# A change to a kernel

A Trainium2 kernel in Tile. Each change is traced through the code before it is run; then its result is given, and at the end why.

## The inputs

From the reference program:

~~~python
D_MODEL = 1024
BATCH = 1
SEQ = 256
DEPTH = 2
N_BRANCH = 4
BRANCH_W = D_MODEL // 4
POOL_WINDOWS = (2, 4, 8, 16)
POOL_GW = BRANCH_W // len(POOL_WINDOWS)
CONV_W = 3
DA_HEADS = 4
DA_HEAD_DIM = BRANCH_W // (2 * DA_HEADS)
DA_V_DIM = 2 * DA_HEAD_DIM
ROPE_THETA = 10000.0
Q_BLOCK = 128
SG_CHUNK = 128
SG_GROUPS = 4
SG_GW = BRANCH_W // SG_GROUPS
N_GROUPS = 4
EXPERTS_PER_GROUP = 4
N_EXPERTS = N_GROUPS * EXPERTS_PER_GROUP
TOP_K = 2
EXPERT_HIDDEN = 256
IN_COLS = BRANCH_W + 3 * BRANCH_W + 3 * BRANCH_W + 2 * BRANCH_W + N_BRANCH * D_MODEL
LN_EPS = 1e-5
NEG_INF = -1e30
DEEPNORM_ALPHA = (2 * DEPTH) ** 0.25
DEEPNORM_BETA = (8 * DEPTH) ** -0.25
kernel_name = 'hybrid_gated_pool_conv_diffattn_sgmlp_hmoe'
_drawn_inputs = setup_inputs
def setup_inputs(seed: int = 0) -> dict:
    key = jax.random.key(seed)
    ks = jax.random.split(key, 32)
    f32 = jnp.float32
    L = DEPTH
    def nrm(k, shape, scale):
        return jax.random.normal(k, shape, f32) * scale
    return {
        'x': nrm(ks[0], (BATCH, SEQ, D_MODEL), 1.0),
        'w_in': nrm(ks[1], (L, D_MODEL, IN_COLS), D_MODEL ** -0.5),
        'pool_w': nrm(ks[2], (L, len(POOL_WINDOWS), POOL_GW, POOL_GW), POOL_GW ** -0.5),
        'pool_scale': 1.0 + nrm(ks[3], (L, BRANCH_W), 0.02),
        'conv_w': nrm(ks[4], (L, CONV_W, BRANCH_W), CONV_W ** -0.5),
        'lam_q1': nrm(ks[5], (L, DA_HEAD_DIM), 0.1),
        'lam_k1': nrm(ks[6], (L, DA_HEAD_DIM), 0.1),
        'lam_q2': nrm(ks[7], (L, DA_HEAD_DIM), 0.1),
        'lam_k2': nrm(ks[8], (L, DA_HEAD_DIM), 0.1),
        'subln_g': 1.0 + nrm(ks[9], (L, DA_V_DIM), 0.02),
        'sg_ln_g': 1.0 + nrm(ks[10], (L, BRANCH_W), 0.02),
        'sg_ln_b': nrm(ks[11], (L, BRANCH_W), 0.02),
        'sg_w': nrm(ks[12], (L, SG_GROUPS, SG_CHUNK, SG_CHUNK), SG_CHUNK ** -0.5),
        'sg_b': 1.0 + nrm(ks[13], (L, SG_GROUPS, SG_CHUNK), 0.02),
        'w_branch': nrm(ks[14], (L, N_BRANCH, BRANCH_W, D_MODEL), BRANCH_W ** -0.5),
        'w_o': nrm(ks[15], (L, D_MODEL, D_MODEL), D_MODEL ** -0.5 * DEEPNORM_BETA),
        'ln1_g': 1.0 + nrm(ks[16], (L, D_MODEL), 0.02),
        'ln1_b': nrm(ks[17], (L, D_MODEL), 0.02),
        'w_rg': nrm(ks[18], (L, D_MODEL, N_GROUPS), D_MODEL ** -0.5),
        'b_rg': nrm(ks[19], (L, N_GROUPS), 0.01),
        'w_re': nrm(ks[20], (L, N_GROUPS, D_MODEL, EXPERTS_PER_GROUP), D_MODEL ** -0.5),
        'b_re': nrm(ks[21], (L, N_GROUPS, EXPERTS_PER_GROUP), 0.01),
        'w_gate': nrm(ks[22], (L, N_EXPERTS, D_MODEL, EXPERT_HIDDEN), D_MODEL ** -0.5),
        'w_up': nrm(ks[23], (L, N_EXPERTS, D_MODEL, EXPERT_HIDDEN), D_MODEL ** -0.5),
        'w_down': nrm(ks[24], (L, N_EXPERTS, EXPERT_HIDDEN, D_MODEL), EXPERT_HIDDEN ** -0.5 * DEEPNORM_BETA),
        'ln2_g': 1.0 + nrm(ks[25], (L, D_MODEL), 0.02),
        'ln2_b': nrm(ks[26], (L, D_MODEL), 0.02),
    }
def setup_inputs(seed=0):
    import zlib
    import numpy as np
    out = dict(_drawn_inputs(seed))
    spreads = {}
    factors = {'pool_scale': 8.0,
     'lam_q1': 3.562,
     'lam_k1': 3.184,
     'lam_q2': 3.397,
     'lam_k2': 6.155,
     'subln_g': 7.321,
     'sg_ln_g': 31.405,
     'sg_ln_b': 29.984,
     'sg_b': 21.436,
     'b_rg': 6.313,
     'b_re': 25.624}
    for name, (base, spread) in spreads.items():
        noise = np.random.default_rng([zlib.crc32(name.encode()), seed]).standard_normal(out[name].shape)
        drawn = base * np.exp(spread * noise) if base else spread * noise
        out[name] = __import__('jax').numpy.asarray(drawn.astype(out[name].dtype))
    for name, factor in factors.items():
        out[name] = (out[name] * factor).astype(out[name].dtype)
    return out
~~~

## The kernel

This version passes the check below. Parts that the changes do not touch are left out, as marked.

~~~python
import math
from contextlib import ExitStack, nullcontext
import numpy as np
import concourse.bass as bass
import concourse.tile as tile
from concourse import mybir
from concourse._compat import with_exitstack
F32 = mybir.dt.float32
F32R = mybir.dt.float32r
BF16 = mybir.dt.bfloat16
I32 = mybir.dt.int32
AF = mybir.ActivationFunctionType
OP = mybir.AluOpType
AX = mybir.AxisListType
L = 2
S = 256
D = 1024
P = 128
KD = D // P
ALPHA = (2 * L) ** 0.25
EPS = 1e-5
NU = 81
SCALE = 32 ** -0.5
RAW = 4
SPL = 8
CAP = 64
MORE = 32
NE = 16
NP = NE // 2
CYCLE = RAW + SPL
FIRST = CYCLE + 3
WARM = 10
FIRST_E = 33
C_COS, C_SIN, C_RC, C_IOTA, C_ODD, C_ID, C_REV, C_15 = 0, 256, 512, 544, 800, 802, 930, 934
C_N = 950
W_PS, W_CW, W_SB, W_R, W_WS, W_PW, W_G1, W_B1 = 0, 2, 8, 12, 172, 684, 940, 948
W_N = 956
B_SUB, B_SG, B_SBB, B_R, B_LAM = 0, 256, 512, 768, 788
B_N = 916
def unit_names():
    n = [("p", c) for c in ("u", "vv", "v", "q", "k", "pool", "gb", "gc", "h")]
    for half in range(2):
        for bi, br in enumerate((0, 1, 3, 2)):
            n += [("t", br, half, 0), ("t", br, half, 1)]
            if bi % 2 == 0:
                n.append(("b", br, {0: 1, 3: 2}[br], half))
    n += [("o", kh, half) for kh in range(2) for half in range(2)]
    n += [("g", e, kh) if kh < 2 else ("d", e) for e in range(NE) for kh in range(3)]
    return n
@with_exitstack
def trunk(ctx: ExitStack, tc: tile.TileContext, x, xT, wu, rows, brow, lnp, cst, ut, out):
    nc = tc.nc
    V, A, G, T = nc.vector, nc.scalar, nc.gpsimd, nc.tensor
    dp = ctx.enter_context(tc.tile_pool(name="dp", bufs=1, space=bass.MemoryType.DRAM))
    x2d = dp.tile([P, 2, D], F32, name="x2d")
    cp = ctx.enter_context(tc.tile_pool(name="cp", bufs=1))
    raw_p = ctx.enter_context(tc.tile_pool(name="raw", bufs=RAW))
    sp_p = ctx.enter_context(tc.tile_pool(name="sp", bufs=SPL))
    mp = ctx.enter_context(tc.tile_pool(name="mp", bufs=1))
    big = ctx.enter_context(tc.tile_pool(name="big", bufs=1))
    sm = ctx.enter_context(tc.tile_pool(name="sm", bufs=2))
    ps_mm = ctx.enter_context(tc.tile_pool(name="ps_mm", bufs=4, space=bass.MemoryType.PSUM))
    ps_dn = ctx.enter_context(tc.tile_pool(name="ps_dn", bufs=2, space=bass.MemoryType.PSUM))
    ps_sm = ctx.enter_context(tc.tile_pool(name="ps_sm", bufs=2, space=bass.MemoryType.PSUM))
    uid = [0]
    def nm(s):
        uid[0] += 1
        return f"{s}{uid[0]}"
    def f32(ap):
        return ap.bitcast(F32)
    def split(src, hi, lo, eng=V):
        A.copy(hi, src)
        eng.tensor_tensor(lo, src, f32(hi), op=OP.subtract)
    def psum():
        return ps_mm.tile([P, 512], F32, tag="mm", name=nm("mm"))
    def psumd():
        return ps_dn.tile([P, 512], F32, tag="dn", name=nm("dn"))
    def psum2():
        return [psumd(), psumd()]
    def psums():
        return ps_sm.tile([P, 512], F32, tag="sm", name=nm("ps"))
    class Unit:
        def __init__(self, l, i, pieces=1, raw=None):
            self.raw = raw if raw is not None else raw_p.tile([P, 2048], F32, tag="raw", name=nm("raw"))
            for q in range(pieces):
                c = slice(q * 2048 // pieces, (q + 1) * 2048 // pieces)
                self.load = nc.sync.dma_start(self.raw[:, c], wu[l * NU + i][:, c])
            self.parts = {}
            self.pool = (0, 1) if l > 0 and i < 3 else (1,) if 3 <= i < 9 else ()
        def quarter(self, q):
            if q % 2 == 0:
                hl = sp_p.tile([P, 2, 1024], F32R, tag="sp", name=nm("sp"))
                self.parts[q // 2] = (hl[:, 0], hl[:, 1])
            c = slice(q % 2 * 512, q % 2 * 512 + 512)
            split(self.raw[:, q * 512:(q + 1) * 512], *(h[:, c] for h in self.parts[q // 2]))
        def half(self, q, eng=None):
            if q not in self.parts:
                eng = eng or (G if q in self.pool else V)
                hl = sp_p.tile([P, 2, 1024], F32R, tag="sp", name=nm("sp"))
                hi, lo = hl[:, 0], hl[:, 1]
                split(self.raw[:, q * 1024:(q + 1) * 1024], hi, lo, eng)
                self.parts[q] = (hi, lo)
            return self.parts[q]
        def views(self, q, k):
            w = 1024 // k
            hi, lo = self.half(q)
            return [(hi[:, i * w:(i + 1) * w], lo[:, i * w:(i + 1) * w]) for i in range(k)]
    def begin():
        xr = raw_p.tile([P, 2048], F32, tag="raw", name=nm("xr"))
        thi = big.tile([P, KD, S], F32R, tag="thi", name=nm("thi"))
        tlo = big.tile([P, KD, S], F32R, tag="tlo", name=nm("tlo"))
# ... lines 112 to 120 left out
    warm = mp.tile([P, 512], BF16, tag="T16b", name="warm")
# ... lines 122 to 127 left out
    cs = cp.tile([P, C_N], F32, name="cs")
    utb = cp.tile([P, 2, P], BF16, name="utb")
# ... lines 130 to 132 left out
    oneb = cp.tile([P, P], BF16, name="oneb")
    G.memset(oneb, 1.0)
    onef = cp.tile([P, P], F32, name="onef")
# ... lines 136 to 144 left out
    identb = cp.tile([P, P], BF16, name="identb")
    G.tensor_copy(identb, ident)
    maskb = utb[:, 1, :]
    idr = cp.tile([P, P], F32R, name="idr")
    G.tensor_copy(idr, ident)
    def rstd_of(var, n, tag):
        v = sm.tile([P, n], F32, tag=tag + "v", name=nm("v"))
        V.tensor_scalar(v, var, EPS, None, op0=OP.add)
        y = sm.tile([P, n], F32, tag=tag + "y", name=nm("y"))
        V.tensor_scalar(y.bitcast(I32), v.bitcast(I32), -0.5, 1597463007.0, op0=OP.mult, op1=OP.add)
        hv = sm.tile([P, n], F32, tag=tag + "hv", name=nm("hv"))
        V.tensor_scalar(hv, v, -0.5, None, op0=OP.mult)
        for _ in range(3):
            a = sm.tile([P, n], F32, tag=tag + "a", name=nm("a"))
# ... lines 159 to 163 left out
            y2 = sm.tile([P, n], F32, tag=tag + "y2", name=nm("y2"))
# ... lines 165 to 167 left out
    def three(ps, pairs, first=True, last=True):
        n = len(pairs) * 3
        i = 0
        for ah, al, bh, bl in pairs:
            for a, b in ((ah, bh), (al, bh), (ah, bl)):
                T.matmul(ps, a, b, start=(first and i == 0), stop=(last and i == n - 1))
                i += 1
    def stats(src, tag, w):
        st = sm.tile([P, len(src), 6], F32, tag=tag + "st", name=nm("st"))
        for i, s_ in enumerate(src):
            V.bn_stats(st[:, i, :], s_)
        mv = sm.tile([P, 2], F32, tag=tag + "mv", name=nm("mv"))
        V.bn_aggr(mv, st)
        return mv, rstd_of(mv[:, 1:2], 1, tag)
    def manual():
        return tc.manual_schedule(engines={mybir.EngineType.PE, mybir.EngineType.Activation, mybir.EngineType.DVE})
    HS = [slice(0, 512), slice(512, 1024)]
    def load_norm(l, i):
        r = []
        for j in range(2):
            r.append(mp.tile([P, D], F32, tag="gate", bufs=2, name=nm("lnp")))
            nc.sync.dma_start(r[j], lnp[l, i + j].partition_broadcast(P))
        return r
    def tr4(src, t, half, ks=range(4)):
        tp = psums()
        for k in ks:
            T.transpose(tp[:, k * P:(k + 1) * P], src[:, t, (half * 4 + k) * P:(half * 4 + k + 1) * P], ident)
        return tp.rearrange("p (k c) -> p k c", k=4)[:, ks[0]:ks[-1] + 1, :]
    def row_to_channels(src, dst, t, half, ks=range(4)):
        A.copy(dst[:, half * 4 + ks[0]:half * 4 + ks[-1] + 1, t * P:(t + 1) * P], tr4(src, t, half, ks))
    def row_to_parts(src, hi, lo, t, half):
        d = (slice(None), slice(half * 4, half * 4 + 4), slice(t * P, (t + 1) * P))
        split(tr4(src, t, half), hi[d], lo[d])
    class Norm:
        def __init__(self, st, mv=None):
            t_ = lambda s_, w=1: sm.tile([P, w], F32, tag="ln" + s_, name=nm("n" + s_))
            self.mv = mv
            if mv is None:
                self.mv = t_("mv", 2)
                V.bn_aggr(self.mv, st)
            self.v, self.y, self.hv, self.nmu, self.a = t_("v"), t_("y"), t_("hv"), t_("nmu"), t_("a")
            V.tensor_scalar(self.v, self.mv[:, 1:2], EPS, None, op0=OP.add)
            V.tensor_scalar(self.y.bitcast(I32), self.v.bitcast(I32), -0.5, 1597463007.0, op0=OP.mult, op1=OP.add)
            V.tensor_scalar(self.hv, self.v, -0.5, None, op0=OP.mult)
            if mv is None:
                V.tensor_scalar(self.nmu, self.mv[:, 0:1], -1.0, None, op0=OP.mult)
        def newton(self):
            V.scalar_tensor_tensor(self.a, self.y, self.hv[:, 0:1], self.y, op0=OP.mult, op1=OP.mult)
            V.scalar_tensor_tensor(self.y, self.a, 1.5, self.y, op0=OP.add, op1=OP.mult)
        def all(self):
            for _ in range(3):
                self.newton()
        def offset(self):
            self.nmr = sm.tile([P, 1], F32, tag="lnnmr", name=nm("nmr"))
            V.tensor_tensor(self.nmr, self.nmu, self.y, op=OP.mult)
        def scale(self, xs, g, src):
            return V.scalar_tensor_tensor(xs, src, self.mv[:, 0:1], g, op0=OP.subtract, op1=OP.mult)
        def shift(self, xs, b):
            return V.scalar_tensor_tensor(xs, xs, self.y[:, 0:1], b, op0=OP.mult, op1=OP.add)
    class Router:
        def __init__(self, nrm, sw, lg, t):
            self.nrm, self.sw, self.lg, self.t = nrm, sw, lg, t
        def new(self, s_, shape, dt=F32):
            return sm.tile([P] + shape, dt, tag="r" + s_, name=nm("r" + s_))
# ... lines 232 to 267 left out
        def both(self):
            self.sel = self.new("sel", [16], BF16)
            V.tensor_tensor(self.sel, *(s_.rearrange("p g e -> p (g e)") for s_ in self.sels), op=OP.add)
        def slot(self, rk):
            self.s16 = self.new("s16", [16])
            V.scalar_tensor_tensor(self.s16, rk, 1.0, self.sel, op0=OP.add, op1=OP.mult)
# ... lines 274 to 304 left out
    def step(gen, n=1):
        for _ in range(n):
            next(gen, None)
    def finish(*gens):
        left = list(gens)
        while left:
            left = [g for g in left if next(g, left) is not left]
    def slots_tile():
        return mp.tile([P, S], F32R, tag="QT", bufs=2, name=nm("QT"))
    def act_tile():
        return mp.tile([P, 256], F32, tag="yc", bufs=2, name=nm("si"))
    def parts_tile():
        return mp.tile([P, 2, 512], F32R, tag="gate", bufs=2, name=nm("yy"))
    def expert_act(ps, gate, si=None):
        si = si or act_tile()
        A.activation(si, ps[:, 0:256], AF.Silu)
        V.scalar_tensor_tensor(si, ps[:, 256:512], gate, si, op0=OP.mult, op1=OP.mult)
        return si
    def parts_of(ps, yy=None):
        yy = parts_tile() if yy is None else yy
        split(ps, yy[:, 0], yy[:, 1])
        return yy
    def tail(l, x_in, mhi, mlo, rw, wg, sw, unit, last):
        tks = [slice(0, P), slice(P, 2 * P)]
        x1 = big.tile([P, 2, D], F32, tag="xtok", name=nm("x1"))
        nc.sync.dma_start(x1, x_in)
        gb1 = load_norm(l, 0)
        rT = big.tile([P, KD, S], F32, tag="acc", name=nm("rT"))
        xh = big.tile([P, 2, D], F32R, tag="thi", name=nm("xh"))
        xl = big.tile([P, 2, D], F32R, tag="tlo", name=nm("xl"))
# ... lines 335 to 340 left out
        feed = [(e, j) for p in range(NP + 1) for e, j in
                ([(2 * p + i, j) for j in range(2) for i in range(2)] if p < NP else [])
                + ([(2 * p - 2 + i, 2) for i in range(2)] if p else [])]
        at = {f_: i for i, f_ in enumerate(feed)}
        us = []
        limit = len(feed) + (0 if last else 4)
        def look(n):
            while len(us) < min(n, limit):
                i = len(us)
                if i >= len(feed):
                    us.append(Unit(l + 1, i - len(feed)))
                else:
                    if i == 8:
                        two.append(mp.tile([P, 4096], F32, tag="T16a", name=nm("w2")))
                    if i in (8, 9):
                        r = two[0][:, (i - 8) * 2048:(i - 7) * 2048]
                    elif i == 10:
                        r = big.tile([P, 2048], F32, tag="acc", name=nm("w1"))
                    else:
                        r = None if (i if i < 8 else i - FIRST) % CYCLE in range(RAW) else sp_p.tile([P, 2048], F32, tag="sp", name=nm("wr"))
                    us.append(Unit(l, FIRST_E + 3 * feed[i][0] + feed[i][1], raw=r))
        two = []
        def raw(e, j):
            i = at[e, j]
            look(min(i + FIRST, FIRST + 8) if i < 11 else i + CYCLE)
            return us[i].raw
        def out_part(t, kh, half):
            three(po[t][half], [(mhi[:, 4 * kh + k, tks[t]], mlo[:, 4 * kh + k, tks[t]], *wo[kh, half][k]) for k in range(4)],
                  first=(kh == 0), last=(kh == 1))
        quarter = {}
        def out_quarter(t, half, q):
            c = slice(q * 256, (q + 1) * 256)
            quarter[q] = (po[t][half] if q == 0 else psumd())[:, :256]
            three(quarter[q], [(mhi[:, 4 * kh + k, tks[t]], mlo[:, 4 * kh + k, tks[t]], wo[kh, half][k][0][:, c], wo[kh, half][k][1][:, c])
                                      for kh in range(2) for k in range(4)])
        def res(t, half, st, qs=(0, 1)):
            c = slice(half * 512 + qs[0] * 256, half * 512 + qs[-1] * 256 + 256)
            ps = po[t][half] if len(qs) == 2 else quarter[qs[0]]
            V.scalar_tensor_tensor(x1[:, t, c], x1[:, t, c], ALPHA, ps, op0=OP.mult, op1=OP.add)
            for q in qs:
                V.bn_stats(st[:, 2 * half + q, :], x1[:, t, half * 512 + q * 256:half * 512 + (q + 1) * 256])
        def parts(t, half, n_):
            xs = x1[:, t, HS[half]]
            A.activation(xs, xs, AF.Identity, bias=n_.nmr, scale=n_.y)
            split(xs, xh[:, t, HS[half]], xl[:, t, HS[half]], G)
        def logits(lg, t, ks):
            for k in ks:
                T.matmul(lg, rT[:, k, tks[t]], wg[:, k, 0:20], start=(k == 0), stop=(k == KD - 1))
        Q = [mp.tile([P, NE, CAP], F32R, tag="qk", bufs=2, name=nm("Q")) for _ in range(2)]
        rts = [None, None]
        def rank(t):
            rk = psums()[:, :16]
            if t == 1:
                T.matmul(rk, oneb, rts[0].sel, start=True, stop=False)
            for i in range(2):
                T.matmul(rk, utb[:, 0, :], rts[t].sels[i].rearrange("p g e -> p (g e)"), start=(t == 0 and i == 0), stop=(i == 1))
            rts[t].both()
            rts[t].slot(rk)
        def slots(t, e0, n):
            V.tensor_tensor(Q[t][:, e0:e0 + n, :], iota[:, None, :CAP].to_broadcast([P, n, CAP]),
                            rts[t].s16[:, e0:e0 + n, None].to_broadcast([P, n, CAP]), op=OP.is_equal)
        xg = [None, None]
        pgs = {}
        def gather(c, k, t):
            if xg[c] is None:
                xg[c] = mp.tile([P, KD, 512], F32, tag="T16b" if c == 0 else "T16a", name=nm("xg"))
            if t == 0:
                pgs[k] = psumd() if c or k in (4, 6) else psums() if k == 5 else psum()
            for i, xx in enumerate((xh, xl)):
                T.matmul(pgs[k], xx[:, t, k * P:(k + 1) * P], Q[t][:, 8 * c:8 * c + 8, :].rearrange("p e s -> p (e s)"),
                         start=(t == 0 and i == 0), stop=(t == 1 and i == 1))
        def gathered(c, k):
            g_, b_ = rw[:, W_G1 + k:W_G1 + k + 1], rw[:, W_B1 + k:W_B1 + k + 1]
            if k % 2 == 0:
                A.activation(xg[c][:, k, :], pgs[k], AF.Identity, bias=b_, scale=g_)
            else:
                V.tensor_scalar(xg[c][:, k, :], pgs[k], g_, b_, op0=OP.mult, op1=OP.add)
        look(8)
        def keep_warm(q, n, ps):
            for _ in range(n):
                T.matmul(ps, idr, q[:, 0:8, :].rearrange("p e s -> p (e s)"), start=True, stop=True)
        with manual():
            st = [sm.tile([P, 4, 6], F32, tag=f"lnst{t}", name=nm("st")) for t in range(2)]
# ... lines 424 to 432 left out
            row_to_channels(x1, rT, 0, 1)
            lg0 = psumd()[:, :20]
            n0.all()
            n0.offset()
# ... lines 437 to 450 left out
            res(1, 1, st[1], (0,))
            lg1 = psumd()[:, :20]
            logits(lg1, 1, range(4))
            row_to_channels(x1, rT, 1, 1, range(0, 2))
# ... lines 455 to 472 left out
            slots(1, 0, 8)
            keep_warm(Q[0], 4, psums())
            for k in range(4):
                gather(0, k, 1)
# ... lines 477 to 484 left out
            gs = sm.tile([P, NP], F32, tag="gs", name=nm("gs"))
            key = sm.tile([P, 16], F32, tag="key", name=nm("key"))
            top = sm.tile([P, 9], F32, tag="top", name=nm("top"))
            topi = sm.tile([P, 9], I32, tag="topi", name=nm("topi"))
            ei = sm.tile([P, 8], I32, tag="ei", name=nm("ei"))
            def slot_gates():
                gp = psumd()[:, :NE * 2].rearrange("p (a b) -> p a b", b=4)
                for p_ in range(NP):
                    for t in range(2):
                        T.matmul(gp[:, p_, :], Q[t][:, 2 * p_:2 * p_ + 2, :].rearrange("p e s -> p (e s)"),
                                 rts[t].gh[:, 2 * p_:2 * p_ + 2, :].rearrange("p a b -> p (a b)"), start=(t == 0), stop=(t == 1))
                for j in range(2):
                    r = slice(j * CAP, (j + 1) * CAP)
                    V.tensor_reduce(gs[r, :], gp[r, :, 2 * j:2 * j + 2], axis=AX.X, op=OP.add)
            def counts():
                cn = psumd()[:, :16]
                for t in range(2):
                    T.matmul(cn, oneb, rts[t].sel, start=(t == 0), stop=(t == 1))
                V.scalar_tensor_tensor(key, cn, 16.0, down15, op0=OP.mult, op1=OP.add)
                V.max(top[:, 0:8], key)
                V.scalar_tensor_tensor(top[:, 8:9], top[:, 0:1], -16.0 * MORE, top[:, 1:2], op0=OP.add, op1=OP.max)
                V.tensor_copy(topi, top)
                V.tensor_scalar(ei, topi[:, 0:8], 15, None, op0=OP.bitwise_and)
                V.tensor_scalar(ei, ei, -3, 45 + l * NU + FIRST_E, op0=OP.mult, op1=OP.add)
            def spare(i, base, q, gt):
                oh = sm.tile([P, 16], F32, tag="oh", name=nm("oh"))
                V.tensor_scalar(oh, key, top[:, i:i + 1], None, op0=OP.is_equal)
                for t in range(2):
                    sg = sm.tile([P, 2], F32, tag="osg", name=nm("osg"))
                    for j, v in enumerate((rts[t].s16, rts[t].g16)):
                        m = sm.tile([P, 16], F32, tag="om", name=nm("om"))
                        V.tensor_tensor(m, v, oh, op=OP.mult)
                        V.tensor_reduce(sg[:, 0:1] if j == 0 else gt[:, t:t + 1], m, axis=AX.X, op=OP.add)
                    V.tensor_scalar(q[t].rearrange("p (j s) -> p j s", j=4),
                                    iota[:, None, base:base + MORE].to_broadcast([P, 4, MORE]), sg[:, 0:1], None, op0=OP.is_equal)
            def fetch(i, ww, wd):
                eu = nc.values_load(ei[0:1, i:i + 1], engines=(mybir.EngineType.SP,), min_val=l * NU + FIRST_E,
                                    max_val=l * NU + FIRST_E + 45)
                for j, w in enumerate((ww[:, 0:2048], ww[:, 2048:4096], wd)):
                    nc.sync.dma_start(w, wu[bass.ds(eu + j, 1)].rearrange("a p c -> p (a c)"))
            def gu(p, kh, ps):
                w = [raw(2 * p + j, kh) for j in range(2)]
                for k in range(4):
                    for j in range(2):
                        c = (p % 4) * P + j * CAP
                        T.matmul(ps[j * CAP:(j + 1) * CAP, :], xg[p // 4][:, 4 * kh + k, c:c + CAP],
                                 w[j][:, k * 512:(k + 1) * 512], start=(kh == 0 and k == 0), stop=(kh == 1 and k == 3))
            def down(p, aT, pd, halves=(0, 1)):
                w = [raw(2 * p + j, 2) for j in range(2)]
                for half in halves:
                    for k in range(2):
                        for j in range(2):
                            c = slice(j * CAP, (j + 1) * CAP)
                            T.matmul(pd[half][c, :], aT[:, k, c], w[j][:, k * 1024 + half * 512:k * 1024 + (half + 1) * 512],
                                     start=(k == 0), stop=(k == 1))
            def scatter(p, qt, yy, halves=(0, 1), ts=(0, 1)):
                for half in halves:
                    for t in ts:
                        for i in range(2):
                            T.matmul(acc[t][half], qt[:, tks[t]], yy[half][:, i], start=(p == 0 and i == 0), stop=(p == NP - 1 and i == 1))
            def residual_parts(t):
                hl = big.tile([P, 2, D], F32R, tag="acc", name=nm("hl"))
                A.mul(hl[:, 0], x1[:, t, :], ALPHA)
                V.scalar_tensor_tensor(hl[:, 1], x1[:, t, :], ALPHA, f32(hl[:, 0]), op0=OP.mult, op1=OP.subtract)
                return hl
            def residual_mm(t, hl):
                for half in range(2):
                    for i in range(2):
                        T.matmul(acc[t][half], idr, hl[:, i, HS[half]], start=False, stop=False)
            def start(p):
                ps = psums()
                gu(p, 0, ps)
                return ps
            def turn(p, si, todo=None, qt=None):
                tp = psums()
                for t in range(2):
                    T.transpose(tp[:, tks[t]], f32(Q[t][:, 2 * p:2 * p + 2, :].rearrange("p e s -> p (e s)")), ident)
                if todo:
                    scatter(*todo)
                for j in range(2):
                    T.transpose(tp[:, S + j * P:S + (j + 1) * P], si[:, j * P:(j + 1) * P], ident)
                aT = mp.tile([P, 2, P], F32, tag="aT", bufs=2, name=nm("aT"))
                A.copy(aT, tp[:, S:].rearrange("p (j q) -> p j q", j=2))
                qt = qt or slots_tile()
                A.copy(qt, tp[:, :S])
                return qt, aT
            def end(p, ps, si=None):
                gu(p, 1, ps)
                return expert_act(ps, gs[:, p:p + 1], si)
            def out_(p, qt, aT):
                pd = [psumd(), psumd()]
                down(p, aT, pd)
                return p, qt, [parts_of(pd[half]) for half in range(2)]
            ps = start(0)
            gu(0, 1, ps)
            slot_gates()
            si = expert_act(ps, gs[:, 0:1])
            counts()
            for t in range(2):
# ... lines 584 to 587 left out
            acc = None
            todo = None
            more = {1: (0, 1, 2, 3), 2: (4, 5, 6, 7)}
            def pair(p, si, todo, ps=None):
                ps = ps or start(p + 1)
                qt, aT = turn(p, si)
                if todo:
                    scatter(*todo)
                si = end(p + 1, ps)
                for k in more.get(p, ()):
                    for t in range(2):
                        gather(1, k, t)
                    gathered(1, k)
                return si, out_(p, qt, aT)
            si, todo = pair(0, si, None)
            acc = [[psum(), psum()] for _ in range(2)]
            for p in range(1, 4):
                si, todo = pair(p, si, todo)
                if p == 1:
                    most = nc.values_load(topi[0:1, 0:1], min_val=0, max_val=16 * S + 15)
                    rest = nc.values_load(topi[0:1, 8:9], min_val=-16 * MORE, max_val=16 * S + 15)
            oo = big.tile([P, 1040], F32, tag="tlo", name=nm("oo"))
# ... lines 610 to 612 left out
            ww = mp.tile([P, 4096], F32, tag="T16b", name=nm("ow"))
            wd = big.tile([P, 2048], F32, tag="thi", name=nm("od"))
        with tc.If(most > 16 * CAP + 15):
            fetch(0, ww, wd)
        with manual():
            hl = residual_parts(0)
            si, todo = pair(4, si, todo)
            residual_mm(0, hl)
            hl = residual_parts(1)
            si, todo = pair(5, si, todo)
            residual_mm(1, hl)
            gb2 = big.tile([P, 2, D], F32, tag="acc", name=nm("lnp"))
            nc.sync.dma_start(gb2, lnp[l, 2:4].partition_broadcast(P))
            ps = start(7)
            scatter(*todo)
        look(limit)
        qt, si7, yy = slots_tile(), act_tile(), [parts_tile() for _ in range(2)]
        def turn6():
            return turn(6, si, qt=qt)[1]
        def end6():
            end(7, ps, si7)
        def out6(aT, half):
            pd = {half: psumd()}
            down(6, aT, pd, (half,))
            parts_of(pd[half], yy[half])
        todo = 6, qt, yy
        overflow(topi, (most, rest), spare, fetch, ww, wd, oo, fq, fg, x1, acc,
                 (turn6, end6, out6, lambda: scatter(*todo, (0, 1), (0,))))
        si = si7
        with manual():
            if last:
                A.activation(gs[:, 0:1], gs[:, 0:1], AF.Square)
            qt, aT = turn(7, si)
            scatter(*todo, (0,), (1,))
            pd = [psumd(), psumd()]
            down(7, aT, pd)
            yl_ = big.tile([P, 2, 2, 512], F32R, tag="xtok", name=nm("yl"))
            yy = []
            for half in range(2):
                yy.append(parts_of(pd[half], yl_[:, half]))
            scatter(*todo, (1,), (1,))
            for t in range(2):
                scatter(7, qt, yy, (0, 1), (t,))
            y = mp.tile([P, 2, D], F32, tag="T16a", name=nm("y"))
            if not last:
                nhi = big.tile([P, KD, S], F32R, tag="thi", name=nm("nhi"))
                nlo = big.tile([P, KD, S], F32R, tag="tlo", name=nm("nlo"))
            def split_next(n):
                for i in n if not last else ():
                    for q in range(2):
                        us[len(feed) + i].half(q, G)
            split_next((0, 1))
            if not last:
                keep_warm(Q[0], 18, psumd())
            st = [sm.tile([P, 2, 6], F32, tag=f"lnst{t}", name=nm("st")) for t in range(2)]
            def done(t, half):
                if last:
                    nc.sync.dma_start(out[t * P:(t + 1) * P, HS[half]], y[:, t, HS[half]])
                else:
                    row_to_parts(y, nhi, nlo, t, half)
            def scale(n_, t, half):
                n_.scale(y[:, t, HS[half]], gb2[:, 0, HS[half]], acc[t][half])
            def shift(n_, t, half):
                n_.shift(y[:, t, HS[half]], gb2[:, 1, HS[half]])
            def norm2(t):
                n_ = Norm(st[t])
                n_.newton()
                for half in range(2):
                    scale(n_, t, half)
                    n_.newton()
                for half in range(2):
                    shift(n_, t, half)
            for half in range(2):
                V.bn_stats(st[0][:, half, :], acc[0][half])
            if last:
                sq = sm.tile([P, 6], F32, tag="sq", name=nm("sq"))
# ... lines 689 to 692 left out
                nmu = sm.tile([P, 1], F32, tag="nmu2", name=nm("nmu"))
# ... lines 694 to 719 left out
                done(1, 1)
            else:
                norm2(0)
                for half in range(2):
# ... lines 724 to 729 left out
                nc.sync.dma_start(x2d, y)
        return None if last else (x2d, nhi, nlo, us[len(feed):])
    def overflow(topi, counts, spare, fetch, ww, wd, oo, q, gt, x1, acc, pair):
        tks = [slice(0, P), slice(P, 2 * P)]
# ... lines 734 to 736 left out
        su = oo[:, 512:576]
        si = oo[:, 576:704]
        aT = oo[:, 704:768].rearrange("p (k s) -> p k s", k=2)
        yo = sp_p.tile([P, 2, 2, 256], F32R, tag="sp", name=nm("yo"))
        qt = slots_tile()
        def chunk(i, base, pair=None):
            if i or base > CAP:
                fetch(i, ww, wd)
                spare(i, base, q, gt)
            pg = psumd()[:, :256]
            for t in range(2):
                for j in range(4):
                    T.matmul(pg[rows4[j], :], q[t][:, :MORE], x1[:, t, j * 256:(j + 1) * 256], start=(t == 0), stop=(t == 1))
            A.copy(xt, pg)
            if pair:
                at = pair[0]()
            tp = psumd()[:, :S]
            for t in range(2):
                T.transpose(tp[:, tks[t]], q[t], ident)
            V.tensor_copy(qt, tp)
            tp = psumd()[:, :S]
            for h in range(2):
                T.transpose(tp[:, tks[h]], xt[:, tks[h]], ident)
            A.copy(xs.rearrange("p (j h) s -> p h j s", h=2), tp.rearrange("p (h j s) -> p h j s", h=2, j=4))
            if pair:
                pair[2](at, 0)
            gp = psumd()[:, :1]
            for t in range(2):
                T.matmul(gp, q[t], gt[:, t:t + 1], start=(t == 0), stop=(t == 1))
            g_ = sm.tile([P, 1], F32, tag="og", name=nm("og"))
            V.tensor_copy(g_, gp)
            ps = psumd()[:, :P].rearrange("p (g c) -> p g c", g=2)
            wv = ww.rearrange("p (k g j c) -> p k j g c", k=KD, g=2, j=4)
            for k in range(KD):
                for j in range(4):
                    T.matmul(ps[rows4[j]], xs[:, k, :], wv[:, k, j], start=(k == 0), stop=(k == KD - 1))
            A.activation(su, ps[:, 0, :], AF.Silu)
            V.scalar_tensor_tensor(si.rearrange("p (b c) -> p b c", b=2), ps[:, 1:2, :].to_broadcast([P, 2, 64]), g_[:, 0:1],
                                   su[:, None, :].to_broadcast([P, 2, 64]), op0=OP.mult, op1=OP.mult)
            if pair:
                pair[2](at, 1)
            tp = psumd()[:, :P]
            T.transpose(tp, si, ident)
            for b in range(2):
                r = slice(b * 64, b * 64 + 64)
                A.copy(aT[r], tp[r].rearrange("p (k b s) -> p b k s", k=2, b=2)[:, b])
            if pair:
                pair[1]()
            pd = psumd()[:, :256]
            for k in range(2):
                for j in range(4):
                    T.matmul(pd[rows4[j], :], aT[:, k, :], wd[:, k * 1024 + j * 256:k * 1024 + (j + 1) * 256],
                             start=(k == 0), stop=(k == 1))
            for b in range(2):
                A.mul(yo[:, 0, b], pd, odd[:, b:b + 1])
                V.scalar_tensor_tensor(yo[:, 1, b], pd, odd[:, b:b + 1], f32(yo[:, 0, b]), op0=OP.mult, op1=OP.subtract)
            if pair:
                pair[3]()
            for t in range(2):
                for half in range(2):
                    r = slice(half * 64, half * 64 + 64)
                    for i_ in range(2):
                        T.matmul(acc[t][half], qt[r, tks[t]], yo[r, i_].rearrange("p b c -> p (b c)"), start=False, stop=False)
        def past(base, i):
            if base == CAP and i == 0:
                with tc.If(counts[0] > 16 * CAP + 15) as c:
                    with manual():
                        chunk(0, CAP, pair)
                    with tc.If(counts[1] > 16 * CAP + 15):
                        past(CAP + MORE, 0)
                        past(CAP, 1)
                with c.Else(), manual():
                    at = pair[0]()
                    pair[1]()
                    for half in range(2):
                        pair[2](at, half)
                    pair[3]()
                return
            k_ = nc.values_load(topi[0:1, i:i + 1], min_val=0, max_val=16 * S + 15)
# ... lines 816 to 823 left out
    def layer(l, x_in, thi, tlo, last, early):
        nxt_u = [0]
        def unit():
            i = nxt_u[0]
            nxt_u[0] += 1
            if i < len(early):
                return early[i]
            return Unit(l, i)
        lam_init = 0.8 - 0.6 * math.exp(-0.3 * l)
        tks = [slice(0, P), slice(P, 2 * P)]
        merged = big.tile([P, 2, D], F32, tag="acc", name=nm("acc"))
        mhi = mlo = None
        if True:
            us = [unit() for _ in range(2)]
            rw = big.tile([P, W_N], F32, tag="rw", name=nm("rw"))
            bc = big.tile([P, B_N], F32, tag="bc", name=nm("bc"))
            with tc.issue_after(early[3].load.ins) if l == 0 else nullcontext():
                nc.sync.dma_start(rw, rows[l])
                nc.sync.dma_start(bc, brow[l].partition_broadcast(P))
            misc = big.tile([P, 2048], F32, tag="xtok", name=nm("misc"))
# ... lines 844 to 846 left out
            ps = {}
            for i, q, t in [(i, q, t) for i in range(2) for q in range(4) for t in range(2)] if l == 0 else \
                    [(i, q, t) for t in range(2) for i in range(2) for q in range(4)]:
                if q == 0:
# ... lines 851 to 865 left out
            wg = big.tile([P, KD, 40], F32, tag="wg", name=nm("wg"))
            V.tensor_tensor(wg[:, :, 0:20], wr, rw[:, W_G1:W_G1 + 8, None].to_broadcast([P, KD, 20]), op=OP.mult)
            V.tensor_tensor(wg[:, :, 20:40], wr, rw[:, W_B1:W_B1 + 8, None].to_broadcast([P, KD, 20]), op=OP.mult)
            wsum = sm.tile([P, 40], F32, tag="wsum", name=nm("wsum"))
            V.tensor_reduce(wsum, wg.rearrange("p k c -> p c k"), axis=AX.X, op=OP.add)
            pw = psums()[:, :40]
            T.matmul(pw, onef, wsum, start=True, stop=True)
            sw = sm.tile([P, 40], F32, tag="sw", name=nm("sw"))
            V.tensor_copy(sw[:, 0:20], pw[:, 0:20])
            V.tensor_tensor(sw[:, 20:40], pw[:, 20:40], bc[:, B_R:B_R + 20], op=OP.add)
            def proj_ch():
                u = unit()
                res = [psum()[:, :S] for _ in range(2)]
                for q in range(2):
                    for j in range(2):
                        c = slice(j * P, (j + 1) * P)
                        three(res[j], [(w[0][:, c], w[1][:, c], thi[:, 4 * q + k, :], tlo[:, 4 * q + k, :])
                                       for k, w in enumerate(u.views(q, 4))], first=(q == 0), last=(q == 1))
                return res
            yhl = mp.tile([P, 2, 4, 2, S], F32R, tag="T16b", name=nm("yhl"))
            yh = [yhl[:, 0, b_] for b_ in range(4)]
            yl = [yhl[:, 1, b_] for b_ in range(4)]
            scr = mp.tile([P, 2 * 1024 + 4 * 272 * 2], F32, tag="T16a", name=nm("scr"))
            sc_n = [0]
            ct_n = [0]
            def ct():
                i = ct_n[0] % 4
                ct_n[0] += 1
                return scr[:, 2048 + i * 544:2048 + (i + 1) * 544].rearrange("p (j t) -> p j t", j=2)
            rot = []
            for name in ("q", "k"):
                res = proj_ch()
                src = mp.tile([P, 2, S], F32, tag="qk", bufs=2, name=nm("qk"))
# ... lines 899 to 907 left out
            def get_lam(after):
                pr = sm.tile([P, 2, 32], F32, tag="lam", name=nm("pr"))
# ... lines 910 to 912 left out
                ls = sm.tile([P, 2], F32, tag="ls", name=nm("ls"))
                V.tensor_reduce(ls, pr, axis=AX.X, op=OP.add)
                le = sm.tile([P, 2], F32, tag="le", name=nm("le"))
                with tc.issue_after(after.ins):
                    A.activation(le, ls, AF.Exp)
                lam = sm.tile([P, 1], F32, tag="lm", name=nm("lm"))
# ... lines 919 to 922 left out
            for t in range(2):
                nk = (t + 1) * P
                po = psums()[:, :256]
                for hp in range(2):
# ... lines 927 to 934 left out
                    mx = sm.tile([P, 2, 2], F32, tag="mx", name=nm("mx"))
# ... lines 936 to 941 left out
                    den = sm.tile([P, 2, 2], F32, tag="den", name=nm("den"))
# ... lines 943 to 958 left out
                    aT = mp.tile([P, 2, 256], F32, tag="aT", bufs=2, name=nm("aT"))[:, :, :nk]
# ... lines 960 to 965 left out
                sq = mp.tile([P, 256], F32, tag="yc", bufs=2, name=nm("sq"))
                A.activation(sq, po, AF.Square, scale=0.125)
                ssum = sm.tile([P, 4], F32, tag="ssum", name=nm("ssum"))
                V.tensor_reduce(ssum, sq.rearrange("p (h e) -> p h e", h=4), axis=AX.X, op=OP.add)
                rs = rstd_of(ssum, 4, "rms")
                yc = mp.tile([P, 256], F32, tag="yc", bufs=2, name=nm("yc"))
# ... lines 972 to 978 left out
            PADW = 16
# ... lines 980 to 1030 left out
            for t in range(2):
                vv = uv[:, t, 256:]
                mv, rs = stats([vv], "sgl", 256)
                vn = mp.tile([P, 256], F32, tag="yc", bufs=2, name=nm("vn"))
# ... lines 1035 to 1037 left out
                yd = mp.tile([P, 256], F32, tag="yc", bufs=2, name=nm("yd"))
# ... lines 1039 to 1049 left out
            for half in range(2):
                wb = None
                for bi, br in enumerate((0, 1, 3, 2)):
                    g_ = mp.tile([P, 2, 512], F32, tag="gate", bufs=2, name=nm("gate"))
# ... lines 1054 to 1073 left out
                if half == 0:
                    mhl = mp.tile([P, 2, KD, S], F32R, tag="T16a", name=nm("mhl"))
# ... lines 1076 to 1088 left out
def constants():
# ... lines 1090 to 1094 left out
    si = np.sin(ang.astype(np.float64)).astype(np.float32).T
    c[:, C_COS:C_COS + 256] = np.tile(co, (8, 1))
    c[:, C_SIN:C_SIN + 256] = np.tile(np.concatenate([-si, si], 0), (4, 1))
# ... lines 1098 to 1116 left out
COLS = {"pool": 0, "gb": 256, "gc": 512, "h": 768, "q": 1024, "k": 1280, "v": 1536, "u": 1792, "vv": 2048}
def kernel(**inputs):
    import concourse.bacc as bacc
    from concourse.bass_utils import run_bass_kernel_spmd
    I = {k: np.asarray(v) for k, v in inputs.items()}
    f = np.float32
    def kt(w):
        k = w.shape[0] // P
        return w.reshape(k, P, w.shape[1]).transpose(1, 0, 2).reshape(P, 2048)
# ... lines 1126 to 1149 left out
    for l in range(L):
# ... lines 1151 to 1161 left out
        brow[l, B_SUB:B_SUB + 256] = np.tile(I["subln_g"][l], 4)
# ... lines 1163 to 1179 left out
    for name, a in arrs.items():
        a = np.ascontiguousarray(a)
        arrays[f"in_{name}_dram"] = a
        args.append(nc.dram_tensor(f"in_{name}_dram", a.shape, mybir.dt.from_np(a.dtype), kind="ExternalInput").ap())
    args.append(nc.dram_tensor("out_0_dram", (S, D), F32, kind="ExternalOutput").ap())
# ... lines 1185 to 1189 left out
~~~

## The check

Each version is built for the chip and then run in the instruction-level simulator with its race detector on. The run must end, and the outputs must be finite and agree with the reference within bounds. A version can fail by a data race, a semaphore race, a deadlock, NaN or inf, wrong values, a read of memory that it has not written, or a refusal by the build. The simulator fills memory that was never written with NaN and refuses most reads of bytes that still belong to an earlier tile. Tile gives a tile its slot at its first write; tiles of one tag take their slots in the order in which the code first writes them, while other ready work may be reordered; a deadlock over slots is found when the kernel is built. The race detector takes semaphore waits and drains, with what follows from them, as order. Queue order serves between TensorE's matmuls and transposes, except in the row-tile case below; on another engine it does not order a compute instruction's write after an earlier compute instruction's read, whatever the distance. It also counts as data races, when nothing orders them, two engines on one PSUM bank and 32-partition quadrant, reads included; two matmuls from different row tiles of one tiling mode into one bank and quadrant; and two Pool instructions in which different Q7 cores both read or both write the same 16 partitions, the cores being counted from each operand's start partition. A wait on an engine's compute instruction covers its earlier compute instructions. Most reads of SBUF or PSUM bytes last written under another tensor's name are refused, padding included.

## Change 1, to the kernel above

~~~diff
--- before.py
+++ after.py
@@ -311,6 +311,8 @@
             left = [g for g in left if next(g, left) is not left]
     def slots_tile():
         return mp.tile([P, S], F32R, tag="QT", bufs=2, name=nm("QT"))
+    def acts_tile():
+        return mp.tile([P, 2, P], F32, tag="aT", bufs=2, name=nm("aT"))
     def act_tile():
         return mp.tile([P, 256], F32, tag="yc", bufs=2, name=nm("si"))
     def parts_tile():
@@ -555,15 +557,13 @@
                 ps = psums()
                 gu(p, 0, ps)
                 return ps
-            def turn(p, si, todo=None, qt=None):
-                tp = psums()
+            def turn(p, si, qt=None, aT=None, tp=None):
+                tp = psums() if tp is None else tp
                 for t in range(2):
                     T.transpose(tp[:, tks[t]], f32(Q[t][:, 2 * p:2 * p + 2, :].rearrange("p e s -> p (e s)")), ident)
-                if todo:
-                    scatter(*todo)
                 for j in range(2):
                     T.transpose(tp[:, S + j * P:S + (j + 1) * P], si[:, j * P:(j + 1) * P], ident)
-                aT = mp.tile([P, 2, P], F32, tag="aT", bufs=2, name=nm("aT"))
+                aT = aT or acts_tile()
                 A.copy(aT, tp[:, S:].rearrange("p (j q) -> p j q", j=2))
                 qt = qt or slots_tile()
                 A.copy(qt, tp[:, :S])
@@ -627,6 +627,8 @@
             scatter(*todo)
         look(limit)
         qt, si7, yy = slots_tile(), act_tile(), [parts_tile() for _ in range(2)]
+        qt7, aT7 = slots_tile(), acts_tile()
+        todo = 6, qt, yy
         def turn6():
             return turn(6, si, qt=qt)[1]
         def end6():
@@ -635,24 +637,24 @@
             pd = {half: psumd()}
             down(6, aT, pd, (half,))
             parts_of(pd[half], yy[half])
-        todo = 6, qt, yy
+        def turn7():
+            scatter(*todo, (0, 1), (0,))
+            turn(7, si7, qt7, aT7, psumd())
         overflow(topi, (most, rest), spare, fetch, ww, wd, oo, fq, fg, x1, acc,
-                 (turn6, end6, out6, lambda: scatter(*todo, (0, 1), (0,))))
-        si = si7
+                 (turn6, end6, out6, turn7))
         with manual():
             if last:
                 A.activation(gs[:, 0:1], gs[:, 0:1], AF.Square)
-            qt, aT = turn(7, si)
             scatter(*todo, (0,), (1,))
             pd = [psumd(), psumd()]
-            down(7, aT, pd)
+            down(7, aT7, pd)
             yl_ = big.tile([P, 2, 2, 512], F32R, tag="xtok", name=nm("yl"))
             yy = []
             for half in range(2):
                 yy.append(parts_of(pd[half], yl_[:, half]))
             scatter(*todo, (1,), (1,))
             for t in range(2):
-                scatter(7, qt, yy, (0, 1), (t,))
+                scatter(7, qt7, yy, (0, 1), (t,))
             y = mp.tile([P, 2, D], F32, tag="T16a", name=nm("y"))
             if not last:
                 nhi = big.tile([P, KD, S], F32R, tag="thi", name=nm("nhi"))
@@ -737,8 +739,9 @@
         su = oo[:, 512:576]
         si = oo[:, 576:704]
         aT = oo[:, 704:768].rearrange("p (k s) -> p k s", k=2)
-        yo = sp_p.tile([P, 2, 2, 256], F32R, tag="sp", name=nm("yo"))
-        qt = slots_tile()
+        yq = sp_p.tile([P, 1280], F32R, tag="sp", name=nm("yq"))
+        yo = yq[:, 0:1024].rearrange("p (i b c) -> p i b c", i=2, b=2)
+        qt = yq[:, 1024:1280]
         def chunk(i, base, pair=None):
             if i or base > CAP:
                 fetch(i, ww, wd)
@@ -758,14 +761,15 @@
             for h in range(2):
                 T.transpose(tp[:, tks[h]], xt[:, tks[h]], ident)
             A.copy(xs.rearrange("p (j h) s -> p h j s", h=2), tp.rearrange("p (h j s) -> p h j s", h=2, j=4))
-            if pair:
-                pair[2](at, 0)
             gp = psumd()[:, :1]
             for t in range(2):
                 T.matmul(gp, q[t], gt[:, t:t + 1], start=(t == 0), stop=(t == 1))
             g_ = sm.tile([P, 1], F32, tag="og", name=nm("og"))
             V.tensor_copy(g_, gp)
-            ps = psumd()[:, :P].rearrange("p (g c) -> p g c", g=2)
+            if pair:
+                pair[1]()
+            bank = psumd()
+            ps = bank[:, :P].rearrange("p (g c) -> p g c", g=2)
             wv = ww.rearrange("p (k g j c) -> p k j g c", k=KD, g=2, j=4)
             for k in range(KD):
                 for j in range(4):
@@ -774,14 +778,14 @@
             V.scalar_tensor_tensor(si.rearrange("p (b c) -> p b c", b=2), ps[:, 1:2, :].to_broadcast([P, 2, 64]), g_[:, 0:1],
                                    su[:, None, :].to_broadcast([P, 2, 64]), op0=OP.mult, op1=OP.mult)
             if pair:
-                pair[2](at, 1)
-            tp = psumd()[:, :P]
+                pair[2](at, 0)
+            tp = bank[:, P:2 * P]
             T.transpose(tp, si, ident)
             for b in range(2):
                 r = slice(b * 64, b * 64 + 64)
                 A.copy(aT[r], tp[r].rearrange("p (k b s) -> p b k s", k=2, b=2)[:, b])
             if pair:
-                pair[1]()
+                pair[2](at, 1)
             pd = psumd()[:, :256]
             for k in range(2):
                 for j in range(4):
~~~

### Trace

1. Hunks in order.
 - `acts_tile()` is new: tag "aT", bufs=2, [P,2,P] F32.
 - `turn` loses `todo` and gains `aT` and `tp`.
 - `tail` creates `qt7` (QT) and `aT7` (aT) ahead of `overflow`, and `todo` is set earlier.
 - `turn7` replaces the lambda. It scatters pair 6 for t=0, then runs `turn(7, ...)` into a "dn" bank. After `overflow`, `down` and `scatter` use `aT7` and `qt7`.
 - In `overflow`, `yq` [P,1280] F32R in tag "sp" holds `yo` (0:1024) and `qt` (1024:1280).
 - In `chunk`, `pair[1]` moves before the gate/up matmuls, the two `pair[2]` calls move later, and the transpose of `si` uses columns 128:256 of `bank`.

2. Call signatures. `turn(p, si)` in `pair` and `turn(6, si, qt=qt)` bind correctly. `turn(7, si7, qt7, aT7, psumd())` binds qt, aT, tp in that order. No printed caller passes `todo` to `turn`. `turn6` reads the closure's `si` (pair 5's result, the activation for pair 6), and nothing rebinds it before `overflow` runs. `todo` keeps the list object, so the later `yy = []` does not disturb it. `tp` is 512 columns wide, which fits `tp[:, S + j * P:...]` up to 512.

3. QT slots. Can three tiles be live in two buffers? Pair 5's tile is last read by `scatter(*todo)` before `look(limit)`. Then `qt` is first written in turn6 and `qt7` in turn7, giving two. The third user, overflow's `qt`, has moved to "sp". `fq` comes from an omitted line; in `chunk` it is used as plain F32 [P,128] operands. After `overflow`, no QT tile is requested in the printed part of `tail`.

4. aT slots across the two branches. The taken branch writes aT6, then aT7. Else creates a second aT6, while aT7 already owns a slot. The first aT6 is last read by `down(6, aT, pd, (1,))` inside the taken branch, so its slot is free when Else is laid out: two buffers suffice. Could Else's ACT write overrun `down(4)` or `down(5)` reads, whose waits may sit only in the other branch? Both `A.copy(aT, tp...)` calls follow PE transposes into `tp` that they must wait for, and those come after the earlier downs on PE. Matmuls complete in program order there, so that wait covers the old reads.

5. "yc" and "gate". `si` and `si7` fill yc's two slots, and `si` dies in turn6. `si7` is written by `pair[1]` and read by turn7 in `pair[3]`, later in both branches. `yy[0]` and `yy[1]` are both written by `pair[2]` before the scatter in turn7.

6. "sp" slots for `yq`, whose first write is now `V.tensor_copy(qt, tp)`, ahead of end6 and out6. Does it need a slot that only those release? `feed` has 4+7*6+2 = 48 entries. With FIRST=15 and CYCLE=12, indices 39..42 go to raw and 43..47 to sp. Indices 31..38 are pair 5 and pair 6 work, consumed by `pair(5, ...)` and earlier. Live in sp are (15,1), (12,2), (13,2), (14,2), (15,2): five of eight. The next layer's four units use tag "raw". Three slots remain, so there is no cycle. A slot is 2048*4 = 8192 bytes; `yq` needs 5120.

7. The fourth next-layer raw load must follow release of index 42 = (14,1), read in `gu(7,1)` inside the block. That read now comes earlier in `chunk` and unchanged in Else. Nothing ahead of it on PE waits for that load: pg, the transposes of turn6, of `q` and of `xt`, and gp use `x1`, `q`, `Q`, `si`, `xt`, `gt` and `ident`. No new cycle arises.

8. "dn" slots in `chunk`, first trip with `pair`: pg #1, q transposes #2, xt transposes #3, gp #4, bank #5, down half 0 #6, down half 1 #7, pd #8, turn7's tp #9. `bank` stays live through #6, so #5 and #6 hold both slots. PE order is gate/up into #5, down half 0 into #6, transpose into #5, down half 1 into #7. #7 needs #5 or #6: #6 ends with ACT copy and DVE subtract, #5 with the ACT copies into `aT`. ACT order is Silu, yy[0] hi, aT copies, yy[1] hi, yo. DVE is si, yy[0] lo, yy[1] lo, yo lo. Each waits on earlier PE work and, on DVE, on earlier ACT results too. #8 and #9 follow the same way.

9. Same bank hazard: does PE write `bank[:, P:2 * P]` while ACT or DVE still reads `ps`? The transpose consumes `si`, written by the DVE instruction that reads `ps[:, 1:2, :]`, and that instruction waits for `su` from ACT's Silu read. Both reads are therefore ordered before the write. Its start flag clears has_written over the bank, but the gate/up sums finished at k = KD-1 and nothing accumulates there later. Readers of `tp` follow the transpose; no later PE write goes into this tile.

10. PSUM for `ps` of pair 7: `start(7)` holds one "sm" slot, and turn6 takes the other. turn7 uses "dn", so no third "sm" is asked for.

11. `yq` operands. `yo[:, 0, b]` is a contiguous run of 256, and `yo[r, i_]` merges "b c" into 512 contiguous columns. `qt` is F32R like `yo`, so the final matmuls keep their types. DVE writes all of columns 1024:1280, ACT and DVE write all of `yo`, each before PE reads. A nested chunk rewrites `qt` after waiting for PE transposes later than the old matmul reads.

12. Row tiles. The last matmuls use partitions 0:64 for `acc[t][0]` and 64:128 for `acc[t][1]`, which are different banks. The turn7 transposes ahead of them are full-height and go to another bank.

13. After the block, `scatter(*todo, (0,), (1,))`, `down(7, aT7, pd)` and `scatter(7, qt7, ...)` read tiles written in either branch; both branches call `pair[3]`. Every accumulation keeps its terms: pair 6 at t=0 in the branch, t=1 outside, pair 7 with stop at p = 7. The removed `turn(7, si)` took with it waits on `si7` and its "sm" bank; the new call carries its own. Lines of `past` and the start of `overflow` are left out; nothing rests on them.

14. Weighing: no fault was found. The riskiest access is the transpose into the second part of `bank`, closed by its dependence on `si`, which depends on `su`. Next is `aT7` first written inside a branch, closed by both branches writing it and by two slots being enough. The forecast is a pass.

Verdict before the run: it passes the check (chance of passing: 88 in 100).

### Result

The version passed the check.

## Why change 1 passed

A near version deadlocked:

~~~text
DeadlockException: Deadlock detected!
Tile ps536_3107 (needed by I-3000, BassTileConditionalBlock from kernel.py::808) is waiting for a slot of tag 'sm' of pool 'ps_sm' (bufs=2); only 1 of that tag's slots is held (by ps501_2843), but this control-flow block can't start until as many are free as its body uses.
If the tiles on a line above must be live at the same time, raise bufs= for their tag or give some of them another tag.
  line 1188, in kernel: with tile.TileContext(nc, schedule_with_timeline_sim=True) as tc:
~~~

From that version to this one:

~~~diff
--- before.py
+++ after.py
@@ -558,6 +558,6 @@
                 gu(p, 0, ps)
                 return ps
-            def turn(p, si, qt=None, aT=None):
-                tp = psums()
+            def turn(p, si, qt=None, aT=None, tp=None):
+                tp = psums() if tp is None else tp
                 for t in range(2):
                     T.transpose(tp[:, tks[t]], f32(Q[t][:, 2 * p:2 * p + 2, :].rearrange("p e s -> p (e s)")), ident)
@@ -640,5 +640,5 @@
         def turn7():
             scatter(*todo, (0, 1), (0,))
-            turn(7, si7, qt7, aT7)
+            turn(7, si7, qt7, aT7, psumd())
         overflow(topi, (most, rest), spare, fetch, ww, wd, oo, fq, fg, x1, acc,
                  (turn6, end6, out6, turn7))
@@ -769,5 +769,6 @@
             if pair:
                 pair[1]()
-            ps = psumd()[:, :P].rearrange("p (g c) -> p g c", g=2)
+            bank = psumd()
+            ps = bank[:, :P].rearrange("p (g c) -> p g c", g=2)
             wv = ww.rearrange("p (k g j c) -> p k j g c", k=KD, g=2, j=4)
             for k in range(KD):
@@ -779,5 +780,5 @@
             if pair:
                 pair[2](at, 0)
-            tp = psums()[:, :P]
+            tp = bank[:, P:2 * P]
             T.transpose(tp, si, ident)
             for b in range(2):
~~~

The tightest place is tag "sm" of `ps_sm`, with two slots. `ps = start(7)` takes one before the conditional block, and its last reader is `expert_act` in `end6`, inside the block. One slot is therefore free at entry.

The printed body now asks for "sm" only through `turn6`, once in each branch. `turn7` passes its own bank, `turn(7, si7, qt7, aT7, psumd())`, and the transpose of `si` uses `tp = bank[:, P:2 * P]`.

In the near version both took `psums()`, so the first trip of the overflow branch used three "sm" tiles and Else two. The message reports one slot held, by `ps501_2843` (likely the tile of `start(7)`), and a block that "can't start until as many are free as its body uses". The block named, at line 808 of the near version, is the nested `tc.If(counts[1] > 16 * CAP + 15)`; its body does not use the tile of `start(7)`, whose slot is still held there, so the wait cannot end. The message does not say which call made `ps536_3107`. The deciding rule comes from the message.

Sharing `bank` is ordered: the transpose reads `si`, which DVE writes after reading `ps` and ACT's `su`. The gate/up sums have stopped by then, so the cleared written-bits harm nothing.

On a chip. No chip run of this version is shown, and a pass in the simulator leaves that open.

The trace in hindsight. The forecast was right. Step 10 looked at the right tag: "turn7 uses "dn", so no third "sm" is asked for". It argued from live tiles and lacked the block-entry rule. By lifetimes alone the near version looks safe too, because `end6`, the last reader of the tile of `start(7)`, comes before the later requests. Step 10 also omitted the transpose of `si`, whose bank step 9 covers.

One clause is false. Step 6: "Indices 31..38 are pair 5 and pair 6 work". Indices 32 and 33 are (8,2) and (9,2), the down weights of pair 4. Its 48 entries, the five "sp" units and index 42 = (14,1) recount correctly.

The pass settles the doubts over "QT", "aT", "dn" and "sp" slots. The origin of `fq` rested on left-out lines.

To carry over. When work moves into a conditional block, check per tag, for nested blocks too, which slots are still held at entry by tiles that the body does not use. A tile whose last reader is inside the block does not free its slot for the block's start.
